# Odd layer schedule: projection halves of the sample chunk split into quarters, with the matching changes in the TensorE, ScalarE and VectorE loops

A Trainium2 kernel in raw Bass, reviewed for correctness before it was run.

## The reference

~~~python
import math
import jax
import jax.numpy as jnp
from jax import lax
import numpy as np
D_MODEL = 1024
BATCH = 1
SEQ = 1024
DEPTH = 2
DEC_BATCH = 8
DEC_SEQ = 8
PAST_LEN = 8192
PAGE_SIZE = 128
N_EVEN = (DEPTH + 1) // 2
N_ODD = DEPTH // 2
RET_HEADS = 4
RET_DK = D_MODEL // 16
RET_DV = D_MODEL // 8
RET_KEY = RET_HEADS * RET_DK
RET_VALUE = RET_HEADS * RET_DV
RET_CHUNK = 128
ROPE_BASE = 10000.0
LRU_WIDTH = D_MODEL // 2
LRU_BLOCKS = 8
LRU_BLOCK = LRU_WIDTH // LRU_BLOCKS
CONV_W = 4
LRU_C = 8.0
GLA_HEADS = 4
GLA_KEY = D_MODEL // 2
GLA_VALUE = D_MODEL
GLA_DK = GLA_KEY // GLA_HEADS
GLA_DV = GLA_VALUE // GLA_HEADS
GLA_RANK = 16
GLA_TAU = 16.0
GLA_CHUNK = 64
D_FF = 4 * D_MODEL
EPS = 1e-6
EVEN_IN = 2 * RET_KEY + 2 * RET_VALUE + 2 * LRU_WIDTH
EVEN_SPLITS = (RET_KEY, 2 * RET_KEY, 2 * RET_KEY + RET_VALUE, 2 * RET_KEY + 2 * RET_VALUE,
               2 * RET_KEY + 2 * RET_VALUE + LRU_WIDTH)
EVEN_MIX = RET_VALUE + LRU_WIDTH
ODD_IN = 2 * GLA_KEY + 2 * GLA_VALUE + GLA_RANK
ODD_SPLITS = (GLA_KEY, 2 * GLA_KEY, 2 * GLA_KEY + GLA_VALUE, 2 * GLA_KEY + 2 * GLA_VALUE)
kernel_name = 'hybrid_retention_rglru_gla_decode_step'
def rmsnorm(x, g):
    xf = x.astype(jnp.float32)
    y = xf * lax.rsqrt(jnp.mean(xf * xf, axis=-1, keepdims=True) + EPS)
    return (y * g.astype(jnp.float32)).astype(x.dtype)
def head_rms(x):
    return x * lax.rsqrt(jnp.mean(x * x, axis=-1, keepdims=True) + EPS)
def rope(x, pos):
    half = x.shape[-1] // 2
    inv = ROPE_BASE ** (-jnp.arange(half, dtype=jnp.float32) / half)
    ang = pos.astype(jnp.float32)[:, None] * inv[None, :]
    cos = jnp.cos(ang)[None, :, None, :]
    sin = jnp.sin(ang)[None, :, None, :]
    x1, x2 = x[..., :half], x[..., half:]
    return jnp.concatenate([x1 * cos - x2 * sin, x1 * sin + x2 * cos], axis=-1)
def retention_chunked(q, k, v, s0):
    B, T, H, _ = q.shape
    C = math.gcd(T, RET_CHUNK)
    n = T // C
    lg = jnp.log1p(-jnp.exp2(-5.0 - jnp.arange(H, dtype=jnp.float32)))
    idx = jnp.arange(C, dtype=jnp.float32)
    rel = idx[:, None] - idx[None, :]
    decay_mask = jnp.where(rel[None] >= 0, jnp.exp(jnp.maximum(rel, 0.0)[None] * lg[:, None, None]), 0.0)
    q_decay = jnp.exp((idx + 1.0)[:, None] * lg[None, :])
    k_decay = jnp.exp((C - 1.0 - idx)[:, None] * lg[None, :])
    chunk_decay = jnp.exp(C * lg)
    def split(a):
        return a.reshape(B, n, C, H, a.shape[-1]).transpose(1, 0, 2, 3, 4)
    def step(s, blk):
        qc, kc, vc = blk
        scores = jnp.einsum('bihd,bjhd->bhij', qc, kc) * decay_mask[None]
        o = (jnp.einsum('bhij,bjhe->bihe', scores, vc)
             + jnp.einsum('bihd,bhde->bihe', qc * q_decay[None, :, :, None], s))
        s = (s * chunk_decay[None, :, None, None]
             + jnp.einsum('bjhd,bjhe->bhde', kc * k_decay[None, :, :, None], vc))
        return s, o
    s, o = lax.scan(step, s0, (split(q), split(k), split(v)))
    return o.transpose(1, 0, 2, 3, 4).reshape(B, T, H, -1), s
def gla_chunked(q, k, v, log_a, s0):
    B, T, H, _ = q.shape
    C = math.gcd(T, GLA_CHUNK)
    n = T // C
    causal = jnp.tril(jnp.ones((C, C), dtype=bool))
    def split(a):
        return a.reshape(B, n, C, H, a.shape[-1]).transpose(1, 0, 2, 3, 4)
    def step(s, blk):
        qc, kc, vc, gc = blk
        b = jnp.cumsum(gc, axis=1)
        diff = b[:, :, None] - b[:, None, :]
        w = jnp.exp(jnp.where(causal[None, :, :, None, None], diff, -jnp.inf))
        scores = jnp.einsum('bihd,bjhd,bijhd->bhij', qc, kc, w)
        o = (jnp.einsum('bhij,bjhe->bihe', scores, vc)
             + jnp.einsum('bihd,bhde->bihe', qc * jnp.exp(b), s))
        b_last = b[:, -1]
        s = (s * jnp.exp(b_last)[..., None]
             + jnp.einsum('bjhd,bjhe->bhde', kc * jnp.exp(b_last[:, None] - b), vc))
        return s, o
    s, o = lax.scan(step, s0, (split(q), split(k), split(v), split(log_a)))
    return o.transpose(1, 0, 2, 3, 4).reshape(B, T, H, -1), s
def causal_conv(x, buf, w, bias):
    T = x.shape[1]
    full = jnp.concatenate([buf, x], axis=1)
    out = bias[None, None, :] + full[:, 0:T] * w[0]
    for i in range(1, CONV_W):
        out = out + full[:, i:i + T] * w[i]
    return out, full[:, -(CONV_W - 1):]
def rg_lru(x, h0, reset, w_a, b_a, w_i, b_i, lam):
    B, T, W = x.shape
    xb = x.reshape(B, T, LRU_BLOCKS, LRU_BLOCK)
    r = jax.nn.sigmoid(jnp.einsum('btnc,ncd->btnd', xb, w_a.astype(jnp.float32)).reshape(B, T, W) + b_a.astype(jnp.float32))
    i = jax.nn.sigmoid(jnp.einsum('btnc,ncd->btnd', xb, w_i.astype(jnp.float32)).reshape(B, T, W) + b_i.astype(jnp.float32))
    log_a = -LRU_C * r * jax.nn.softplus(-lam.astype(jnp.float32))
    a = jnp.exp(log_a)
    mult = jnp.where(reset[None, :, None], 1.0, jnp.sqrt(-jnp.expm1(2.0 * log_a)))
    b = mult * (i * x)
    b = b.at[:, 0].add(a[:, 0] * h0)
    def combine(lhs, rhs):
        a1, b1 = lhs
        a2, b2 = rhs
        return a1 * a2, a2 * b1 + b2
    _, h = lax.associative_scan(combine, (a, b), axis=1)
    return h, h[:, -1]
def even_mixer(h, pos, ret_s, lru_h, conv_buf, w_in, w_out, conv_w, conv_b, w_a, b_a, w_i, b_i, lam):
    B, T, _ = h.shape
    proj = (h @ w_in).astype(jnp.float32)
    q, k, v, g, xr, xg = jnp.split(proj, EVEN_SPLITS, axis=-1)
    q = rope(q.reshape(B, T, RET_HEADS, RET_DK), pos)
    k = rope(k.reshape(B, T, RET_HEADS, RET_DK), pos) * (RET_DK ** -0.5)
    v = v.reshape(B, T, RET_HEADS, RET_DV)
    ret_o, ret_new = retention_chunked(q, k, v, ret_s.astype(jnp.float32))
    ret_out = jax.nn.silu(g) * head_rms(ret_o).reshape(B, T, RET_VALUE)
    xc, conv_new = causal_conv(xr, conv_buf.astype(jnp.float32), conv_w.astype(jnp.float32), conv_b.astype(jnp.float32))
    hr, lru_new = rg_lru(xc, lru_h.astype(jnp.float32), pos == 0, w_a, b_a, w_i, b_i, lam)
    lru_out = hr * jax.nn.gelu(xg)
    mix = jnp.concatenate([ret_out, lru_out], axis=-1).astype(h.dtype) @ w_out
    return mix, ret_new.astype(ret_s.dtype), lru_new.astype(lru_h.dtype), conv_new.astype(conv_buf.dtype)
def odd_mixer(h, gla_s, w_in, w_gate2, b_gate, norm_w, w_out):
    B, T, _ = h.shape
    proj = (h @ w_in).astype(jnp.float32)
    q, k, v, r, glr = jnp.split(proj, ODD_SPLITS, axis=-1)
    q = q.reshape(B, T, GLA_HEADS, GLA_DK) * (GLA_DK ** -0.5)
    k = k.reshape(B, T, GLA_HEADS, GLA_DK)
    v = v.reshape(B, T, GLA_HEADS, GLA_DV)
    gate_logit = glr @ w_gate2.astype(jnp.float32) + b_gate.astype(jnp.float32)
    log_a = (jax.nn.log_sigmoid(gate_logit) / GLA_TAU).reshape(B, T, GLA_HEADS, GLA_DK)
    o, s_new = gla_chunked(q, k, v, log_a, gla_s.astype(jnp.float32))
    o = head_rms(o) * norm_w.astype(jnp.float32)
    mix = (jax.nn.silu(r) * o.reshape(B, T, GLA_VALUE)).astype(h.dtype) @ w_out
    return mix, s_new.astype(gla_s.dtype)
def trunk(x, pos, ret_s, lru_h, conv_buf, gla_s, norm_mix, norm_mlp, norm_final,
          w_in_even, w_out_even, conv_w, conv_b, lru_w_a, lru_b_a, lru_w_i, lru_b_i, lru_lambda,
          w_in_odd, gla_w_gate2, gla_b_gate, gla_norm, w_out_odd, w_up, w_down):
    rets, lrus, convs, glas = [], [], [], []
    for layer in range(DEPTH):
        h = rmsnorm(x, norm_mix[layer])
        if layer % 2 == 0:
            e = layer // 2
            m, rs, lh, cb = even_mixer(h, pos, ret_s[e], lru_h[e], conv_buf[e], w_in_even[e], w_out_even[e],
                                       conv_w[e], conv_b[e], lru_w_a[e], lru_b_a[e], lru_w_i[e], lru_b_i[e],
                                       lru_lambda[e])
            rets.append(rs)
            lrus.append(lh)
            convs.append(cb)
        else:
            o = layer // 2
            m, gs = odd_mixer(h, gla_s[o], w_in_odd[o], gla_w_gate2[o], gla_b_gate[o], gla_norm[o], w_out_odd[o])
            glas.append(gs)
        x = x + m
        h = rmsnorm(x, norm_mlp[layer])
        x = x + jnp.square(jax.nn.relu(h @ w_up[layer])) @ w_down[layer]
    y = rmsnorm(x, norm_final)
    return y, jnp.stack(rets), jnp.stack(lrus), jnp.stack(convs), jnp.stack(glas)
def setup_inputs(seed: int = 0) -> dict:
    key = jax.random.key(seed)
    ks = jax.random.split(key, 28)
    def nrm(k, shape, scale):
        return jax.random.normal(k, shape, jnp.float32) * scale
    radius = jax.random.uniform(ks[20], (N_EVEN, LRU_WIDTH), jnp.float32, 0.9, 0.999)
    return {
        'x_prompt': nrm(ks[0], (BATCH, SEQ, D_MODEL), 1.0),
        'x_sample': nrm(ks[1], (DEC_BATCH, DEC_SEQ, D_MODEL), 1.0),
        'state_ret': nrm(ks[2], (N_EVEN, DEC_BATCH, RET_HEADS, RET_DK, RET_DV), 0.1),
        'state_lru': nrm(ks[3], (N_EVEN, DEC_BATCH, LRU_WIDTH), 0.5),
        'state_conv': nrm(ks[4], (N_EVEN, DEC_BATCH, CONV_W - 1, LRU_WIDTH), 1.0),
        'state_gla': nrm(ks[5], (N_ODD, DEC_BATCH, GLA_HEADS, GLA_DK, GLA_DV), 0.1),
        'norm_mix': 1.0 + nrm(ks[6], (DEPTH, D_MODEL), 0.02),
        'norm_mlp': 1.0 + nrm(ks[7], (DEPTH, D_MODEL), 0.02),
        'norm_final': 1.0 + nrm(ks[8], (D_MODEL,), 0.02),
        'w_in_even': nrm(ks[9], (N_EVEN, D_MODEL, EVEN_IN), D_MODEL ** -0.5),
        'w_out_even': nrm(ks[10], (N_EVEN, EVEN_MIX, D_MODEL), EVEN_MIX ** -0.5),
        'conv_w': nrm(ks[11], (N_EVEN, CONV_W, LRU_WIDTH), CONV_W ** -0.5),
        'conv_b': nrm(ks[12], (N_EVEN, LRU_WIDTH), 0.02),
        'lru_w_a': nrm(ks[13], (N_EVEN, LRU_BLOCKS, LRU_BLOCK, LRU_BLOCK), LRU_BLOCK ** -0.5),
        'lru_b_a': nrm(ks[14], (N_EVEN, LRU_WIDTH), 0.02),
        'lru_w_i': nrm(ks[15], (N_EVEN, LRU_BLOCKS, LRU_BLOCK, LRU_BLOCK), LRU_BLOCK ** -0.5),
        'lru_b_i': nrm(ks[16], (N_EVEN, LRU_WIDTH), 0.02),
        'lru_lambda': jnp.log(radius) - jnp.log1p(-radius),
        'w_in_odd': nrm(ks[17], (N_ODD, D_MODEL, ODD_IN), D_MODEL ** -0.5),
        'gla_w_gate2': nrm(ks[18], (N_ODD, GLA_RANK, GLA_KEY), GLA_RANK ** -0.5),
        'gla_b_gate': nrm(ks[19], (N_ODD, GLA_KEY), 0.02),
        'gla_norm': 1.0 + nrm(ks[21], (N_ODD, GLA_DV), 0.02),
        'w_out_odd': nrm(ks[22], (N_ODD, GLA_VALUE, D_MODEL), GLA_VALUE ** -0.5),
        'w_up': nrm(ks[23], (DEPTH, D_MODEL, D_FF), D_MODEL ** -0.5),
        'w_down': nrm(ks[24], (DEPTH, D_FF, D_MODEL), 0.5 * D_FF ** -0.5),
    }
def reference(x_prompt, x_sample, state_ret, state_lru, state_conv, state_gla,
              norm_mix, norm_mlp, norm_final, w_in_even, w_out_even, conv_w, conv_b,
              lru_w_a, lru_b_a, lru_w_i, lru_b_i, lru_lambda,
              w_in_odd, gla_w_gate2, gla_b_gate, gla_norm, w_out_odd, w_up, w_down):
    n_p = x_prompt.shape[0]
    dt = x_prompt.dtype
    pos_prompt = jnp.arange(x_prompt.shape[1], dtype=jnp.int32)
    pos_sample = PAST_LEN + jnp.arange(x_sample.shape[1], dtype=jnp.int32)
    ret0 = jnp.zeros((N_EVEN, n_p, RET_HEADS, RET_DK, RET_DV), dt)
    lru0 = jnp.zeros((N_EVEN, n_p, LRU_WIDTH), dt)
    conv0 = jnp.zeros((N_EVEN, n_p, CONV_W - 1, LRU_WIDTH), dt)
    gla0 = jnp.zeros((N_ODD, n_p, GLA_HEADS, GLA_DK, GLA_DV), dt)
    y_prompt, ret_p, lru_p, conv_p, gla_p = trunk(
        x_prompt, pos_prompt, ret0, lru0, conv0, gla0, norm_mix, norm_mlp, norm_final,
        w_in_even, w_out_even, conv_w, conv_b, lru_w_a, lru_b_a, lru_w_i, lru_b_i, lru_lambda,
        w_in_odd, gla_w_gate2, gla_b_gate, gla_norm, w_out_odd, w_up, w_down)
    y_sample, ret_s, lru_s, conv_s, gla_s = trunk(
        x_sample, pos_sample, state_ret, state_lru, state_conv, state_gla, norm_mix, norm_mlp, norm_final,
        w_in_even, w_out_even, conv_w, conv_b, lru_w_a, lru_b_a, lru_w_i, lru_b_i, lru_lambda,
        w_in_odd, gla_w_gate2, gla_b_gate, gla_norm, w_out_odd, w_up, w_down)
    return (y_prompt, y_sample, ret_p, ret_s, lru_p, lru_s, conv_p, conv_s, gla_p, gla_s)
_drawn_inputs = setup_inputs
def setup_inputs(seed=0):
    import zlib
    import numpy as np
    out = dict(_drawn_inputs(seed))
    spreads = {}
    factors = {'norm_mlp': 2.972,
     'norm_final': 2.987,
     'lru_b_a': 8.0,
     'lru_b_i': 7.286,
     'gla_b_gate': 6.762,
     'gla_norm': 6.558}
    for name, (base, spread) in spreads.items():
        noise = np.random.default_rng([zlib.crc32(name.encode()), seed]).standard_normal(out[name].shape)
        drawn = base * np.exp(spread * noise) if base else spread * noise
        out[name] = jnp.asarray(drawn.astype(out[name].dtype))
    for name, factor in factors.items():
        out[name] = (out[name] * factor).astype(out[name].dtype)
    return out
~~~

## The kernel before

This version passed the check below.

Parts that the change does not touch are left out, as marked.

~~~python
from contextlib import ExitStack
import numpy as np
import concourse.bass as bass
from concourse import mybir
ALU = mybir.AluOpType
ACT = mybir.ActivationFunctionType
AX = mybir.AxisListType
F32 = mybir.dt.float32
F32R = mybir.dt.float32r
U32 = mybir.dt.uint32
P = 128
D = 1024
KT = D // P
SEQ = 1024
NS, LS = 8, 8
TS = NS * LS
T = SEQ + TS
PAST = 8192
EPS = 1e-6
GROUPS = [(0, 384), (384, 384), (768, T - 768)]
ENDS = [(0, 416), (416, 416), (832, T - 832)]
CH = 128
CHUNKS = [(c * CH, CH) for c in range(SEQ // CH)] + [(SEQ, TS)]
LAST = len(CHUNKS) - 1
RH, RDK, RDV = 4, 64, 128
HALF = RDK // 2
GH, GDK, GDV = 4, 128, 256
LT = 4
LEVELS = 7
FINE = 4
SPLIT = 4
SLEVELS = 3
TAU = 16.0
FF = 4 * D
FCH = 4
NFC = FF // (FCH * P)
N_EVEN_IN = 20
N_OUT = 8
N_MLP = 2 * FF // P
N_ODD_IN = 25
B_EVEN_IN = 0
B_EVEN_OUT = B_EVEN_IN + N_EVEN_IN
B_MLP0 = B_EVEN_OUT + N_OUT
B_ODD_IN = B_MLP0 + N_MLP
B_ODD_OUT = B_ODD_IN + N_ODD_IN
B_MLP1 = B_ODD_OUT + N_OUT
N_STEPS = B_MLP1 + N_MLP
MLP_BODY = ([("up", 1, j) for j in range(4)] + [("down", 0, j) for j in range(4)]
            + [("up", 2, j) for j in range(4)] + [("down", 1, j) for j in range(4)])
MLP_HEAD = [("up", 0, j) for j in range(4)]
MLP_TAIL = [("up", 7, j) for j in range(4)] + [("down", 6, j) for j in range(4)] + [("down", 7, j) for j in range(4)]
MLP_TURNS = (NFC - 2) // 2
HT = T // 2
BN = HT // 2
KORD = (0, 2, 1, 3)
BLOCKS = NFC - 1
PRODUCTS = (("A11", 0, 6, True), ("S1", 1, 0, True), ("S3", 2, 2, True), ("S2", 4, 4, True),
            ("S4", 6, 0, False), ("A12", 5, 6, False), ("A22", 3, 2, False))
LAST_BANK = ((4, 5, 0), (1, 6, 7))
LAST_AFTER = ((2, 2, 1), (1, 0, 0))
END_BANK = (4, 5, 0, 1, 6, 2, 3)
SECOND = (B_EVEN_IN + 1, B_MLP0 + 1, B_ODD_IN + 1, B_MLP1 + 1)
MS_BANK = (6, 7, 6)
APART = tuple(range(B_EVEN_IN + 9, B_EVEN_IN + 16, 2))
EARLY = (B_EVEN_IN + 2, 0)
APART_G2 = B_ODD_OUT
HIGH_BY_ACT = range(B_ODD_IN + 2, B_ODD_IN + 24)
def second(n):
    return isinstance(n, int) and n in SECOND
def apart(n):
    return isinstance(n, int) and n in APART
def early(n, g):
    return isinstance(n, int) and (n, g) == EARLY
def ms_bank(r, g):
    return MS_BANK[g] if r else 6
C_NORM = 0
C_CW = 40
C_CB = 56
C_BA = 60
C_BI = 64
C_LAM = 68
C_BG = 72
C_GN = 76
N_PRM = 78
A_ID, A_MASK, A_MASKS = 0, 128, 640
A_DQ, A_DQS, A_DK, A_DKS = 896, 1024, 1088, 1216
A_OH, A_GC = 1280, 1288
N_CSA = 1292
G_ID, G_MASK = 0, P
G_MASKS = G_MASK + CH + FINE * CH // 2
G_OH = G_MASKS + TS + SLEVELS * TS // 2
G_RS = G_OH + NS
N_CSG = G_RS + TS
N_CST = max(N_CSA, N_CSG)
EORDER = [0, 1, 2, 3, 4, 5, LAST, 6, 7]
NORM_BANK = (3, 4, 5, 7)
LOGS = "natural_log_exp_and_others"
def even_schedule():
# ... lines 99 to 109 left out
    for k, c in enumerate(EORDER):
# ... lines 111 to 131 left out
        else:
            s += [("RB", c), ("RBU", c), ("RN1", 2), ("RHL", 6), ("RHL", 7), ("RLL", 3)]
    assert not halves
    s += [("RNM", 2, h) for h in range(RH)] + [("RT",)]
    return s
# ... lines 137 to 143 left out
UNITS = odd_units()
UNIT_AT = {u: n for n, u in enumerate(UNITS)}
ORDER = [0, 1, 2, 3, 4, 5, 8, 6, 7]
PLACES = [(h, c) for h in range(GH) for c in ORDER]
PAIRS = NS // 2
CU_BANK = (7, 5, 7, 5)
def fillers(h):
# ... lines 151 to 154 left out
    else:
        own = groups(("q", h + 1), ("k", h + 1)) + (groups(("r", h - 1)) if h else [])
        own += groups(("v", h + 1, 0), ("v", h + 1, 1))
        counts = [1, 2, 1, 2, 1, 1, 3, 2, 2] if h else [1, 1, 1, 1, 1, 1, 2, 2, 2]
    assert len(own) == sum(counts)
    return [[own.pop(0) for _ in range(n)] for n in counts]
def prepare(e, turn):
# ... lines 162 to 170 left out
def odd_schedule():
    S = lambda unit: [("S", UNIT_AT[unit], g) for g in range(3)]
    low, q0, k0, v0, v1 = (S(u) for u in UNITS[:5])
    s = low + q0[:1] + [("GL",)] + q0[1:] + k0[:1] + [("L", 0, 0), ("L", 0, 1)] + k0[1:2] + [("SPA", 0, 0, 1), ("L", 0, 2)]
    s += k0[2:] + [("SPD", 0, 0, 1), ("SPA", 0, 1, 3)] + v0[:1]
    first = [part for turn in range(3) for part in prepare(0, turn)]
    s += first[0] + first[1] + v0[1:2] + first[2] + [("SPD", 0, 1, 3)] + v0[2:] + first[3] + v1[:1] + first[4]
    s += [("L", 1, 0), ("L", 1, 1)] + v1[1:2] + first[5]
    s += [("A", 0, 0), ("A2", 0, 0), ("L", 1, 2)] + v1[2:] + prepare(1, 0)[0] + prepare(1, 0)[1] + [("SPA", 1, 0, 1)]
    for h in range(GH):
        fill = fillers(h)
        for p, c in enumerate(ORDER):
            k = 9 * h + p
            e = 3 * h + p // 3
            turn = (p + 1) % 3
            prep = prepare(e + 2 if turn == 0 else e + 1, turn)
            last = k == len(PLACES) - 1
            half = [("S", u, g, part) for u, g in fill[p] for part in range(2)]
            take = lambda n: [half.pop(0) for _ in range(min(n, len(half)))]
            soft = lines = None
            if h < GH - 1:
                soft = {2: 0, 5: 1, 8: 2}.get(p)
                lines = {1: 0, 4: 1, 7: 2}.get(p) if h else None
            if not last:
                s += (take(1) if p == 8 else []) + [("A",) + PLACES[k + 1]] + take(1)
                s.append(("A2",) + PLACES[k + 1])
                if lines is not None:
                    s.append(("L", h + 1, lines))
                if k + 1 == len(PLACES) - 1:
                    s += [("MIX", 0), ("MIX", 1)]
            if soft is not None:
                s.append(("SPD", h + 1, soft, soft + 1))
                if h == 0 and soft < 2:
                    s.append(("SPA", 1, soft + 1, soft + 2))
            norm = p % 3 == 0 and e > 0
            if c == LAST:
                if len(half) > 3:
                    s += take(1)
                s.append(("B", h, c))
                for i in range(PAIRS):
                    s += [("CO", h, i), ("CU", h, i)] + take(1)
                    if i == 1:
                        s += prep[0]
                s += half + [("GNM", h, 1)] + prep[1]
            else:
                if last:
                    s += [("MIX", 3), ("MH", 4), ("MH", 5), ("MEH", 6)] + take(2)
                elif not norm or len(half) > 1:
                    s += take(1)
                s += ([] if norm else prep[0]) + [("B", h, c)]
                if last:
                    s += [("GN1", h, 2), ("ML", 4)]
                s += half
                if norm:
                    s += [("GNM",) + divmod(e - 1, 3)] + prep[0]
                s += prep[1]
                if p % 3 == 1 and k > 1:
                    s.append(("GN2",) + divmod(e - 1, 3))
                if k + 1 == len(PLACES) - 1:
                    s.append(("MIX", 2))
            if p % 3 == 2 and not last:
                s.append(("GN1", h, p // 3))
            if lines is not None:
                s.append(("SPA", h + 1, lines, lines + 1))
    s += [("ML", 5), ("MEL", 6), ("MEH", 7), ("GNM", GH - 1, 2), ("GMIX",), ("MEL", 7), ("GN2", GH - 1, 2), ("MT", 6), ("MT", 7)]
    return s
def build(nc, xT, ws, prm_in, csa, csg, cs_in, wla, wli, wg2_in, st_ret, st_lru, st_conv, st_gla,
          yT, retp_o, rets_o, lru_o, conv_o, glap_o, glas_o, x_spill):
    ctx = ExitStack()
    with ctx:
        def sb(name, shape, dt=F32):
            return ctx.enter_context(nc.sbuf_tensor(name, shape, dt))
        def freed(name, shape, dt=F32):
            with nc.sbuf_tensor(name, shape, dt) as t:
                return t
        def sem(name):
            return ctx.enter_context(nc.semaphore(name))
        X = sb("X", [P, 8, T])
        RA0 = freed("RA0", [P, 2, 8, T], F32R)
        GA = freed("GA", [P, 16, T])
        RA1 = sb("RA1", [P, 2, 8, T], F32R)
        EB = freed("EB", [P, 16, T])
        RB = sb("RB", [P, 2, 8, T], F32R)
        WR = sb("WR", [P, 2, 1024])
        WH = sb("WH", [P, 2, 1024], F32R)
        WL = sb("WL", [P, 2, 1024], F32R)
        WS = freed("WS", [P, 2, 768], F32R)
        CST = sb("CST", [P, 1536])
        RS = sb("RS", [P, T])
        FEW = sb("FEW", [P, N_PRM + 4])
        PRM, ZERO, EPST = FEW[:, 0:N_PRM], FEW[:, N_PRM:N_PRM + 2], FEW[:, N_PRM + 2:]
        ONES = sb("ONES", [P, P])
        N_SMALL = 3456
        RAWR = freed("RAWR", [P, 4, T], F32R)
        RAW = freed("RAW", [P, 4, T])
        SMALL = sb("SMALL", [P, N_SMALL + T])
        EV = OD = SMALL[:, 0:N_SMALL]
        TR = SMALL[:, N_SMALL:N_SMALL + T]
        LW = TR[:, 0:1024].rearrange("p (w f n) -> p w f n", w=2, f=4)
        KV, MK = TR[:, 0:768], TR[:, 0:1024]
        block_cols = RA1[:, :, :, :].rearrange("p a t n -> p (a t n)")
        BS = block_cols[:, 0:28 * HT].rearrange("p (s h k n) -> p s h k n", s=7, h=2, k=2)
        S16 = GA[:, 14:16, :].rearrange("p a (b n) -> p (a b) n", b=2)
        H7 = RB[:, 0, 4:8, :]
        SQ2 = GA[:, 4, :]
        SR = EV[:, 0:256].rearrange("p (a d) -> p a d", a=2)
        SC = [EV[:, 256:768], EV[:, 2136:2648]]
        KVT = [KV, EV[:, 1368:2136]]
        KM = [w.rearrange("p (b d) -> p b d", b=2) for w in (EV[0:TS, 2648:3160], EV[0:TS, 768:1280])]
        SM = EV[:, 1024:1368]
        MIXED = [4, 5, 6, 7, 0, 1, 2, 3]
        PS = ctx.enter_context(nc.psum_tensor("PS", [P, 8, 512], F32))
        SQT = TR[:, :]
        CO = SM[:, 0:108].rearrange("p (f s w) -> p f s w", f=4, s=9)
        LO = SM[:, 108:144].rearrange("p (f s) -> p f s", f=4)
        H0 = SM[:, 144:176].rearrange("p (f s) -> p f s", f=4)
        CV = SM[:, 176:272].rearrange("p (f s w) -> p f s w", f=4, s=8)
        LV = SM[:, 272:336].rearrange("p (v f) -> p v f", f=4)
        TM = SM[:, 336:344]
# ... lines 290 to 292 left out
        QW = 4
        QC = 1024 // QW
# ... lines 295 to 363 left out
        RST = [EB[:, 2 + a, 0:NS * P].rearrange("p (b d) -> p b d", b=NS) for a in range(2)]
        KN = EB[:, 14:16, :]
        NB = EB[:, 0:2, :].rearrange("p a t -> p (a t)")[:, 0:RH * 384].rearrange("p (h n) -> p h n", h=RH)
# ... lines 367 to 371 left out
        GLR = GA[:, 6, :]
        gKM = GA[0:TS, 6, 0:NS * GDK].rearrange("p (b d) -> p b d", b=NS)
        gscr = GA[:, 7:16, :].rearrange("p a t -> p (a t)")
        at = [0]
        def take(n):
            at[0] += n
            return gscr[:, at[0] - n:at[0]]
# ... lines 379 to 383 left out
        GDEC = OD[:, 2944:2960]
        gRT = [OD[:, 2560:2944], OD[:, 3072:3456]]
        rounded = RA1[:, :, :, :].rearrange("p a t n -> p (a t n)")[0:96, 7 * T + at[0]:]
        GLH, WGH = rounded[:, 0:T], rounded[:, T:T + GH * GDK]
# ... lines 388 to 395 left out
        RING = [3 * t + g for t in range(8) for g in range(3) if (t, g) not in ((6, 2), (7, 2))]
# ... lines 397 to 433 left out
        N_AHEAD = sum(i[0] == "L" for i in odd[:odd.index(("B", 0, 0))])
# ... lines 435 to 448 left out
        def _(sp):
# ... lines 450 to 461 left out
            for w, src in enumerate((wla, wli)):
                for half in range(2):
                    sp.dma_start(LW[64 * half:64 * (half + 1), w, :, 64 * half:64 * (half + 1)],
                                 src[half]).then_inc(lw_loaded, 16)
            with sp.Fori(1, N_STEPS // 2) as i:
                for slot in range(2):
# ... lines 468 to 481 left out
        def _(pool):
            def parts(n, half, slot, first):
                pool.wait_ge(w_loaded[slot], 16 * half + 16)
                pool.wait_ge(gemm_done, 6 * n - 6)
                for q in range(QW):
# ... lines 487 to 542 left out
            for slot in range(2):
                parts(B_ODD_IN + slot, B_ODD_IN // 2, slot, False)
            with pool.Fori(HIGH_BY_ACT[0] // 2, HIGH_BY_ACT[-1] // 2 + 1) as i:
                for slot in range(2):
                    low_part(2 * i + slot, slot)
            with pool.Fori(HIGH_BY_ACT[-1] // 2 + 1, B_MLP1 // 2 + 2) as i:
                for slot in range(2):
                    parts(2 * i + slot, i, slot, False)
            parts(B_MLP1 + 3, (B_MLP1 + 3) // 2, (B_MLP1 + 3) % 2, False)
            mlp(B_MLP1, 1)
            pool.wait_ge(gemm_done, 6 * (B_MLP1 + 56))
            for j in range(4):
                n = N_STEPS - 4 + j
                pool.wait_ge(w_loaded[n % 2], 16 * (n // 2) + 16)
                nc.gpsimd.tensor_tensor(RB[:, 0, j, 0:1024], WR[:, n % 2, :], ZERO[:, 0:1].to_broadcast([P, 1024]),
                                        ALU.add).then_inc(w_high, QW)
                pool.wait_ge(w_high, QW * (n + 1))
                nc.gpsimd.tensor_tensor(RB[:, 1, j, 0:1024], WR[:, n % 2, :], RB[:, 0, j, 0:1024].bitcast(F32),
                                        ALU.subtract).then_inc(w_split, QW)
        @block.tensor
        def _(pe):
            def mm(out, lhsT, rhs, start, stop):
                return nc.tensor.matmul(out, lhsT, rhs, start=start, stop=stop, skip_group_check=True)
            def group(n, slot, g, src, tiles, w0, o=0, two=False, after_two=False, signal=2, part=None):
                if g == 0 and o == 0 and part != 1:
                    pe.wait_ge(w_split, QW * (n + 1))
                if apart(n) and n == APART[0] and part != 1:
                    pe.wait_ge(gates_read, 6 * LT)
                if not second(n) and not early(n, g) and part != 1:
                    pe.wait_ge(psum_free, bank_free(n, g, o, two, after_two))
                s, size = GROUPS[g]
                out = PS[:, bank(n, g), 0:size]
                for j, k in enumerate(tiles):
                    wh = WH[:, slot, (w0 + j) * P:(w0 + j + 1) * P]
                    wl = WL[:, slot, (w0 + j) * P:(w0 + j + 1) * P]
                    hi, lo = src[:, 0, k, s:s + size], src[:, 1, k, s:s + size]
                    mm(out, wh, hi, j == 0 and part != 1, False)
                    mm(out, wh, lo, False, False)
                    last = mm(out, wl, hi, False, j == len(tiles) - 1 and part != 0)
                if part != 0:
                    last.then_inc(gemm_done, signal)
            def step(n, slot, src, after_two=False, norm=None):
                for g in range(3):
                    group(n, slot, g, src, range(KT), 0, after_two=after_two)
                    if g == 0 and norm is not None:
                        rms_end(norm)
            def first_step(n, src, f, norm=None, after_two=False, order=range(KT), between=None):
                slot = n % 2
                pe.wait_ge(w_split, QW * (n + 1))
                for at, k in enumerate(order):
                    if at == 1 and between is not None:
                        between()
                    if n or at:
                        pe.wait_ge(h_low, 8 * f + at + 1)
                    for g, (s, size) in enumerate(GROUPS):
                        if n == 0 and at == 0:
                            pe.wait_ge(h0_low, g + 1)
                        if at == 0 and n:
                            if bank(n, g) == g:
                                pe.wait_ge(psum_free, bank_free(n, g, 0, False, after_two))
                            else:
                                pe.wait_ge(gsc_masked, len(PLACES) - 1)
                        out = PS[:, bank(n, g), 0:size]
                        wh, wl = WH[:, slot, k * P:(k + 1) * P], WL[:, slot, k * P:(k + 1) * P]
                        hi, lo = src[:, 0, k, s:s + size], src[:, 1, k, s:s + size]
                        mm(out, wh, hi, at == 0, False)
                        mm(out, wh, lo, False, False)
                        last = mm(out, wl, hi, False, at == KT - 1)
                        if at == KT - 1:
                            last.then_inc(gemm_done, 2)
                if norm is not None:
                    rms(norm)
            def rms_group(g, r):
# ... lines 616 to 627 left out
            def up_step(n, slot, j, free):
                pe.wait_ge(w_split, QW * (n + 1))
                for g, (s, size) in enumerate(GROUPS):
# ... lines 631 to 637 left out
                    for k in range(KT):
                        wh, wl = WH[:, slot, k * P:(k + 1) * P], WL[:, slot, k * P:(k + 1) * P]
                        hi, lo = RB[:, 0, k, s:s + size], RB[:, 1, k, s:s + size]
                        mm(out, wh, hi, k == 0, False)
                        mm(out, wh, lo, False, False)
                        last = mm(out, wl, hi, False, k == KT - 1)
                    last.then_inc(gemm_done, 2)
            def down_blocks(n, slot, j, layer, sig, made):
# ... lines 646 to 780 left out
            for item in even:
# ... lines 782 to 819 left out
                elif kind == "RA":
# ... lines 821 to 833 left out
                    if before("RCU", item):
                        pe.wait_ge(s_updated, state(LAST, PAIRS - 1, 0) + 1)
                    for a in range(2):
                        last = nc.tensor.transpose(PS[0:n, 3, 128 * a:128 * (a + 1)], EB[:, 12 + a, s:s + n], ident)
# ... lines 838 to 878 left out
                elif kind == "RCO":
# ... lines 880 to 883 left out
                    for b in (2 * i, 2 * i + 1):
                        for j in range(2):
                            last = mm(by_head[:, 2 * j:2 * j + 2, LS * b:LS * (b + 1)], RST[j][:, b, :],
                                      X[:, 2 * j:2 * j + 2, SEQ + LS * b:SEQ + LS * (b + 1)], False, b == NS - 1 and j == 1)
                    if i == PAIRS - 1:
                        last.then_inc(o_done, 1)
                elif kind == "RCU":
# ... lines 891 to 928 left out
                                                    start=True, stop=True)
                        continue
                    keys = both if v else gK(h)[:, s:s + n]
                    at = n + n // 2 * v
                    out = flat[0:n, at:at + n // 2].rearrange("p (b n) -> p b n", n=1 << v)
                    last = nc.tensor.matmul(out, keys, halves(both, v)[1], start=True, stop=True)
                return last
            ident = CST[:, G_ID:G_ID + P]
            for item in odd:
                kind = item[0]
                if kind == "S":
                    u, g = item[1:3]
                    n = B_ODD_IN + u
                    if len(item) == 4:
                        half = range(KT // 2 * item[3], KT // 2 * (item[3] + 1))
                        group(n, n % 2, g, RB, half, half[0], part=item[3])
                    elif u > 0:
                        group(n, n % 2, g, RB, range(KT), 0)
                        if u == 1 and g == 0:
                            rms_end(2)
                    elif g == 0:
                        first_step(n, RB, 3, 2, after_two=True)
                elif kind == "L":
                    h, g = item[1:]
                    s, size = GROUPS[g]
                    i = nth(*item) - 1
                    pe.wait_ge(gl_ready, 2)
                    if i < 2:
                        pe.wait_ge(rs_log, 3 * 3)
                    elif i < N_AHEAD:
                        pe.wait_ge(lg_read, i - 1)
                    else:
                        pe.wait_ge(gs_updated, updates_before(item))
                        pe.wait_ge(gn_log, ahead("GNM", *item))
                    nc.tensor.matmul(PS[:, lg_bank(i), 0:size], WGH[:, GDK * h:GDK * (h + 1)], GLH[:, s:s + size],
                                     start=True, stop=True).then_inc(lg_done, 1)
                elif kind == "A":
# ... lines 966 to 976 left out
                    if c == 7:
                        pe.wait_ge(gs_updated, update(h, LAST, PAIRS - 1) + 1)
                    nc.tensor.transpose(PS[0:n, 5, 0:128], gKD[e % 2][:, loc:loc + n], ident)
                    for v in range(2):
# ... lines 981 to 990 left out
                elif kind == "B":
# ... lines 992 to 1016 left out
                    last.then_inc(go_done, 1)
                    if ahead("GNM", *item):
                        pe.wait_ge(gn_log, ahead("GNM", *item))
                    if ahead("L", *item):
                        pe.wait_ge(lg_read, ahead("L", *item))
# ... lines 1022 to 1035 left out
                elif kind == "CU":
                    h, i = item[1:]
                    kvt = gKVT[place(h, LAST) % 2]
                    if i == 0:
                        pe.wait_ge(gkm_built, h + 1)
                        pe.wait_ge(gn_log, ahead("GNM", *item))
                    if i == 1:
                        pe.wait_ge(gkv_copied, place(h, LAST) + 2)
# ... lines 1044 to 1048 left out
                elif kind == "GNM":
                    h, g = item[1:]
                    size = GROUPS[g][1]
                    if (h, g) != (GH - 1, 2):
                        pe.wait_ge(gn_sum, 3 * h + g + 1)
                        pe.wait_ge(gs_updated, update(h, LAST, PAIRS - 2) + 1 if g == 1 else updates_before(item))
                        nc.tensor.matmul(PS[:, 7, 0:size], ONES[:, :], gSQ[:, 0:size], start=True, stop=True).then_inc(gn_ms, 1)
            def last_head_sum():
# ... lines 1057 to 1070 left out
        def _(act):
# ... lines 1072 to 1076 left out
            A = nc.scalar.activation
# ... lines 1078 to 1109 left out
            def mlp(n0, layer, f, gain, norm):
# ... lines 1111 to 1114 left out
                def combine(n, squared, made, q):
# ... lines 1116 to 1123 left out
                    A(BS[:, 3:5, 0, q, :], pair_of(RAW[:, 2 * q + 1, :]), ACT.Copy).then_inc(bs_high, 1)
                def first_weights(n, half, slot):
                    act.wait_ge(w_loaded[slot], 16 * half + 16)
                    act.wait_ge(gemm_done, 6 * n - 6)
                    A(WH[:, slot, :], WR[:, slot, :], ACT.Copy).then_inc(wa_high, 1)
                def sum_weights(slot, j, sig):
# ... lines 1130 to 1138 left out
                    A(WS[:, 0, 0:512], WR[:, slot, 0:512], ACT.Copy).then_inc(w_high, QW)
                def up(n, half, slot, j, squared, made, sig):
                    if j % 2 == 0:
                        combine(n, squared, made, j // 2)
# ... lines 1143 to 1148 left out
                    squares(n, j, range(1, 3))
                def down(n, half, slot, j, sig, between=None):
                    if j < 3:
                        first_weights(n + 1, half, 1 - slot)
# ... lines 1153 to 1258 left out
            for item in even:
# ... lines 1260 to 1277 left out
                elif kind == "L2":
# ... lines 1279 to 1285 left out
                    if f == LT - 1:
                        act.wait_ge(l2_done, LT)
                        act.dma_start(EB[:, 12:14, :], cs_in).then_inc(cs_loaded, 16)
                        act.dma_start(lru_o, LO).then_inc(stored, 16)
                        act.dma_start(conv_o, CO).then_inc(stored, 16)
                elif kind == "DECAY":
                    act.wait_ge(decay_done, 1)
# ... lines 1293 to 1309 left out
                elif kind == "RA":
# ... lines 1311 to 1315 left out
                    if k > 1:
                        then = EORDER[k - 2]
                        act.wait_ge(o_done, k - 1)
                        act.wait_ge(u_done, state(then, PAIRS - 1, 1) + 1)
                    A(kv[0:n, 0:256].rearrange("p (h a i) -> p a h i", h=RH, a=2),
                      PS[0:n, 3, 0:256].rearrange("p (a h i) -> p a h i", h=RH, a=2), ACT.Copy).then_inc(kv_copied, 1)
                    act.wait_ge(kv_turned, 2 * k + 2)
                    A(kv[0:n, 256:768], PS[0:n, 4, :], ACT.Copy).then_inc(kv_copied, 1)
                elif (kind == "RB" and item[1] < LAST) or item == ("RCO", PAIRS - 1):
                    c = item[1] if kind == "RB" else LAST
                    k = EORDER.index(c)
                    s, n = CHUNKS[c]
# ... lines 1328 to 1361 left out
                elif kind == "RES":
                    act.wait_ge(kv_turned, 2 * len(EORDER))
                    for m in range(4):
                        act.dma_start(EB[:, 4 + m, :], xT[m]).then_inc(xr_loaded[m], 16)
                elif kind == "RT":
# ... lines 1367 to 1370 left out
                    for h in range(RH):
                        act.wait_ge(mix_done, h + 1)
                        A(RA1[:, 0, h, 768:T], X[:, h, 768:T], ACT.Copy).then_inc(h_high, 1)
                    act.wait_ge(s_updated, 2 * PAIRS + 8)
                    act.dma_start(retp_o, SR[:, :, :].rearrange("p a d -> p (a d)")).then_inc(stored, 16)
            act.wait_ge(sc_done, len(EORDER))
            for m in range(4, KT):
                act.dma_start(EB[:, 8 + m, :], xT[m]).then_inc(xr_loaded[m], 16)
            act.wait_ge(rs_stored, 32)
            act.wait_ge(stored, 48)
            outputs(B_EVEN_OUT, 2, 1, 1)
            mlp(B_MLP0, 0, 3, 2, 2)
            act.dma_start(WG2, wg2_in).then_inc(g_loaded, 16)
            act.dma_start(CST[:, 0:N_CSG], csg).then_inc(csg_loaded, 16)
            def next_high(n):
                act.wait_ge(w_loaded[n % 2], 16 * (n // 2) + 16)
                act.wait_ge(gemm_done, 6 * n - 6)
                A(WH[:, n % 2, :], WR[:, n % 2, :], ACT.Copy).then_inc(w_high, QW)
            for item in odd:
                kind = item[0]
                if kind == "S" and item[2] == 0 and item[3:] != (1,) and B_ODD_IN + item[1] + 1 in HIGH_BY_ACT:
                    next_high(B_ODD_IN + item[1] + 1)
                if kind == "GL":
                    act.wait_ge(g_loaded, 16)
                    A(WGH, WG2, ACT.Copy).then_inc(gl_high, 1)
                    act.wait_ge(psum_free, made(("low",)))
                    A(GLH, GLR[0:96, :], ACT.Copy).then_inc(gl_high, 1)
                elif kind == "SPA":
                    h, g0, g1 = item[1:]
                    cols = slice(GROUPS[g0][0], GROUPS[g1 - 1][0] + GROUPS[g1 - 1][1])
                    logs()
                    act.wait_ge(lg_read, nth("L", h, g1 - 1))
                    link(A(gB(h)[:, cols], gSP(h)[:, cols], ACT.Abs))
                    link(A(gB(h)[:, cols], gB(h)[:, cols], ACT.Exp, scale=-1.0))
                    A(gB(h)[:, cols], gB(h)[:, cols], ACT.Ln, bias=EPST[:, 1:2]).then_inc(lg_soft, 1)
                elif kind == "DE":
# ... lines 1407 to 1439 left out
                elif kind == "A":
# ... lines 1441 to 1444 left out
                    if k > 1:
                        then = PLACES[k - 2]
                        act.wait_ge(go_done, k - 1)
                        act.wait_ge(gu_done, update(*then, pair=PAIRS - 1) + 1)
                    A(gKVT[k % 2][0:n, :], PS[0:n, 5, 0:384], ACT.Copy).then_inc(gkv_copied, 1)
                    if c == 3:
# ... lines 1451 to 1453 left out
                    if c == 1 and h:
                        act.wait_ge(gs_updated, update(h - 1, 7) + 1)
                        act.dma_start(glap_o[h - 1], gST).then_inc(gp_stored, 16)
                elif (kind == "B" and item[2] < LAST) or (kind == "CO" and item[2] == PAIRS - 1):
                    h = item[1]
                    c = item[2] if kind == "B" else LAST
# ... lines 1460 to 1464 left out
                    if c == 6:
                        act.wait_ge(gs_updated, update(h, LAST, PAIRS - 1) + 1)
                        act.dma_start(glas_o[h], gSB).then_inc(gsb_stored, 16)
                elif kind == "GN1":
                    h, g = item[1:]
                    s, size = GROUPS[g]
                    act.wait_ge(go_copied, 9 * h + 3 * (g + 1))
                    if h or g:
                        act.wait_ge(gn_done, 3 * h + g)
                    A(gSQ.rearrange("p (v t) -> p v t", v=2)[:, :, 0:size], X[:, 2 * h:2 * h + 2, s:s + size],
                      ACT.Square).then_inc(gn_sq, 1)
                elif kind == "GNM":
                    h, g = item[1:]
                    size = GROUPS[g][1]
                    other(ACT.Ln)
                    act.wait_ge(gn_ms, 3 * h + g + 1)
                    A(gSQ[:, 0:size], PS[:, 7, 0:size], ACT.Ln, bias=EPST[:, 0:1], scale=1.0 / GDV).then_inc(gn_log, 1)
                    logs()
                    act.wait_ge(gn_log, 3 * h + g + 1)
                    A(gSQ[:, 0:size], gSQ[:, 0:size], ACT.Exp, scale=-0.5).then_inc(gn_rs, 1)
                elif kind == "S" and item[3:] != (0,):
                    u, g = item[1:3]
                    if UNITS[u][0] == "r":
                        other(ACT.Silu)
                        act.wait_ge(psum_free, made(UNITS[u], g))
                        dst = odd_dst(u, g)
                        A(dst, dst, ACT.Silu).then_inc(r_silu, 1)
                elif kind in ("MIX", "MH"):
                    k = item[1]
                    if k == 0:
                        act.wait_ge(gsc_done, len(PLACES))
                        act.wait_ge(gkv_turned, len(PLACES))
                        act.wait_ge(gu_done, update(GH - 1, LAST, PAIRS - 1) + 1)
                        act.wait_ge(gmix_done, 18)
                    high(4, k, RA1, None)
                elif kind == "MEH":
# ... lines 1501 to 1521 left out
        def _(dve):
            V = nc.vector
# ... lines 1524 to 1532 left out
            def low(f, k, dst, gain, at=None, counts=1):
                dve.wait_ge(h_high, 8 * f + (k if at is None else at) + 1)
                hi = dst[:, 0, k, :].bitcast(F32)
                if gain is None:
                    V.tensor_tensor(dst[:, 1, k, :], X[:, k, :], hi, ALU.subtract).then_inc(h_low, 1)
                else:
                    V.scalar_tensor_tensor(dst[:, 1, k, :], X[:, k, :], prm(C_NORM + 8 * gain + k), hi,
                                           ALU.mult, ALU.subtract).then_inc(h_low, counts)
            def add_square(r, k, SQ):
# ... lines 1542 to 1564 left out
            def mlp(n0, layer, f, gain, norm):
# ... lines 1566 to 1572 left out
                def combine(made, q):
# ... lines 1574 to 1580 left out
                    dve.wait_ge(bs_high, made + 2)
                    lower(slice(5, 7), pair_of(second)).then_inc(bs_low, 1)
                    dve.wait_ge(bs_low, made + 2)
                    V.tensor_tensor(b11, b12, b11, ALU.subtract).then_inc(bs_t, 1)
# ... lines 1585 to 1592 left out
                    dve.wait_ge(bs_high, made + 4)
                    lower(slice(3, 5), pair_of(second)).then_inc(bs_low, 1)
                    dve.wait_ge(bs_low, made + 4)
                def block_low(k):
                    dve.wait_ge(a_high, 4 * layer + k + 1)
                    V.tensor_tensor(RAWR[:, k, :], RAW[:, k, :], H7[:, k, :].bitcast(F32), ALU.subtract).then_inc(a_low, 1)
                def piece_s16(j, part):
                    x = X[:, 2 * j, HT:T] if part == 0 else X[:, 2 * j + 1, HT * (part - 1):HT * part]
                    step(V.tensor_tensor(x, x, S16[:, j, :], ALU.add))
# ... lines 1602 to 1698 left out
            OUT_AT = [(0, 0, 0, 0, 0), (0, 2, 4, 6, 8), (0, 0, 1, 2, 3)]
# ... lines 1700 to 1792 left out
            for item in even:
# ... lines 1794 to 1902 left out
                elif kind == "RCU":
                    i, j = item[1:]
                    u = state(LAST, i, j)
                    dve.wait_ge(u_done, u + 1)
                    for half in range(2):
                        rows = slice(64 * half, 64 * (half + 1))
                        pair = PS[rows, NORM_BANK[(2 * i + j) % RH], :].rearrange("p (b n) -> p b n", b=2)[:, :, 128 * half:128 * (half + 1)]
                        last = V.scalar_tensor_tensor(RST[j][rows, 2 * i:2 * i + 2, :], RST[j][rows, 2 * i:2 * i + 2, :],
                                                      CST[rows, A_GC + 2 + j:A_GC + 3 + j], pair, ALU.mult, ALU.add)
                        if half == 0:
                            step(last)
                    settle()
                    last.then_inc(s_updated, 1)
                    if j == 1 and i + 2 < PAIRS:
                        mask_keys(i + 2)
                elif kind == "RN2":
# ... lines 1919 to 1955 left out
                    late_low(2)
                    late_low(3)
            dve.wait_ge(h_low, 16)
            outputs(B_EVEN_OUT, 0, 2, 1, 1, lambda m: m + (4 if m < 4 else 8))
            mlp(B_MLP0, 0, 3, 2, 2)
            def gate(j):
                t, g = j // 3, j % 3
                dve.wait_ge(r_silu, j + 1)
                r = odd_dst(UNIT_AT[("r", t)], g)
                V.tensor_tensor(X[:, t, grp(g)], X[:, t, grp(g)], r, ALU.mult).then_inc(gmix_done, 1)
            dve.wait_ge(square_used, 7 * 3)
            step(V.memset(MK[:, :], 0.0))
            waiting = []
            for item in odd:
                kind = item[0]
                if kind == "S" and item[3:] != (0,):
                    u, g = item[1:3]
                    n = B_ODD_IN + u
                    if UNITS[u][0] == "r":
                        j = 3 * UNITS[u][1] + g
                        if j in RING and RING.index(j) > 1:
                            dve.wait_ge(gmix_done, RING.index(j) - 1)
                        project(n, g, odd_dst(u, g), 2)
                        while waiting:
                            gate(waiting.pop(0))
                        if j in RING:
                            waiting.append(j)
                    elif UNITS[u][0] == "q":
                        s, size = GROUPS[g]
                        dve.wait_ge(rs_ready, 3 * 2 + g + 1)
                        dve.wait_ge(gemm_done, 6 * n + 2 * (g + 1))
# ... lines 1987 to 2159 left out
                elif kind == "MT":
                    k = item[1]
                    if k == 6:
                        dve.wait_ge(go_done, len(PLACES))
                        dve.wait_ge(gp_stored, 16 * GH)
                    dve.wait_ge(h_high, 8 * 4 + k + 1)
# ... lines 2166 to 2178 left out
def constants():
    f32 = np.float32
    pos = np.concatenate([np.arange(SEQ), np.tile(PAST + np.arange(LS), NS)]).astype(f32)
    inv = (10000.0 ** (-np.arange(HALF) / HALF)).astype(f32)
    ang = (pos[None, :] * inv[:, None]).astype(f32).astype(np.float64)
    cs = np.stack([np.tile(np.cos(ang), (RH, 1)), np.tile(np.sin(ang), (RH, 1))], 1).astype(f32)
# ... lines 2185 to 2252 left out
def kernel(**inputs):
# ... lines 2254 to 2282 left out
    args = [nc.dram_tensor(k, v.shape, F32, kind="ExternalInput").ap() for k, v in arrays.items()]
    args += [nc.dram_tensor(k, s, F32, kind="ExternalOutput").ap() for k, s in outs.items()]
    args.append(nc.dram_tensor("x_spill", (P, KT, T), F32, kind="Internal").ap())
# ... lines 2286 to 2297 left out
~~~

## The change

In the sample chunk of each head, the projection matmuls that fill TensorE time are cut finer, from half groups of four K-tiles to quarters of two. While quarters are left, one then goes between a `CO` and its `CU`, and another after the `CU`, so TensorE has work during these state updates. `group` learns a middle part that neither opens nor closes the accumulation. The ScalarE and VectorE loops act on a group only at its first or last piece.

~~~diff
--- before.py
+++ after.py
@@ -206,13 +206,15 @@
             if c == LAST:
                 if len(half) > 3:
                     s += take(1)
                 s.append(("B", h, c))
+                quarters = [item + (sub,) for item in half for sub in range(2)]
+                half = []
                 for i in range(PAIRS):
-                    s += [("CO", h, i), ("CU", h, i)] + take(1)
+                    s += [("CO", h, i)] + quarters[2 * i:2 * i + 1] + [("CU", h, i)] + quarters[2 * i + 1:2 * i + 2]
                     if i == 1:
                         s += prep[0]
-                s += half + [("GNM", h, 1)] + prep[1]
+                s += quarters[2 * PAIRS:] + [("GNM", h, 1)] + prep[1]
             else:
                 if last:
                     s += [("MIX", 3), ("MH", 4), ("MH", 5), ("MEH", 6)] + take(2)
                 elif not norm or len(half) > 1:
@@ -563,24 +565,24 @@
         def _(pe):
             def mm(out, lhsT, rhs, start, stop):
                 return nc.tensor.matmul(out, lhsT, rhs, start=start, stop=stop, skip_group_check=True)
             def group(n, slot, g, src, tiles, w0, o=0, two=False, after_two=False, signal=2, part=None):
-                if g == 0 and o == 0 and part != 1:
+                if g == 0 and o == 0 and part in (None, 0):
                     pe.wait_ge(w_split, QW * (n + 1))
-                if apart(n) and n == APART[0] and part != 1:
+                if apart(n) and n == APART[0] and part in (None, 0):
                     pe.wait_ge(gates_read, 6 * LT)
-                if not second(n) and not early(n, g) and part != 1:
+                if not second(n) and not early(n, g) and part in (None, 0):
                     pe.wait_ge(psum_free, bank_free(n, g, o, two, after_two))
                 s, size = GROUPS[g]
                 out = PS[:, bank(n, g), 0:size]
                 for j, k in enumerate(tiles):
                     wh = WH[:, slot, (w0 + j) * P:(w0 + j + 1) * P]
                     wl = WL[:, slot, (w0 + j) * P:(w0 + j + 1) * P]
                     hi, lo = src[:, 0, k, s:s + size], src[:, 1, k, s:s + size]
-                    mm(out, wh, hi, j == 0 and part != 1, False)
+                    mm(out, wh, hi, j == 0 and part in (None, 0), False)
                     mm(out, wh, lo, False, False)
-                    last = mm(out, wl, hi, False, j == len(tiles) - 1 and part != 0)
-                if part != 0:
+                    last = mm(out, wl, hi, False, j == len(tiles) - 1 and part in (None, 1))
+                if part in (None, 1):
                     last.then_inc(gemm_done, signal)
             def step(n, slot, src, after_two=False, norm=None):
                 for g in range(3):
                     group(n, slot, g, src, range(KT), 0, after_two=after_two)
@@ -940,9 +942,13 @@
                     u, g = item[1:3]
                     n = B_ODD_IN + u
                     if len(item) == 4:
                         half = range(KT // 2 * item[3], KT // 2 * (item[3] + 1))
-                        group(n, n % 2, g, RB, half, half[0], part=item[3])
+                        if len(item) == 5:
+                            quarter = half[2 * item[4]:2 * item[4] + 2]
+                            group(n, n % 2, g, RB, quarter, quarter[0], part=item[3] if item[3] == item[4] else 2)
+                        else:
+                            group(n, n % 2, g, RB, half, half[0], part=item[3])
                     elif u > 0:
                         group(n, n % 2, g, RB, range(KT), 0)
                         if u == 1 and g == 0:
                             rms_end(2)
@@ -1387,9 +1393,9 @@
                 act.wait_ge(gemm_done, 6 * n - 6)
                 A(WH[:, n % 2, :], WR[:, n % 2, :], ACT.Copy).then_inc(w_high, QW)
             for item in odd:
                 kind = item[0]
-                if kind == "S" and item[2] == 0 and item[3:] != (1,) and B_ODD_IN + item[1] + 1 in HIGH_BY_ACT:
+                if kind == "S" and item[2] == 0 and item[3:] in ((), (0,), (0, 0)) and B_ODD_IN + item[1] + 1 in HIGH_BY_ACT:
                     next_high(B_ODD_IN + item[1] + 1)
                 if kind == "GL":
                     act.wait_ge(g_loaded, 16)
                     A(WGH, WG2, ACT.Copy).then_inc(gl_high, 1)
@@ -1481,9 +1487,9 @@
                     A(gSQ[:, 0:size], PS[:, 7, 0:size], ACT.Ln, bias=EPST[:, 0:1], scale=1.0 / GDV).then_inc(gn_log, 1)
                     logs()
                     act.wait_ge(gn_log, 3 * h + g + 1)
                     A(gSQ[:, 0:size], gSQ[:, 0:size], ACT.Exp, scale=-0.5).then_inc(gn_rs, 1)
-                elif kind == "S" and item[3:] != (0,):
+                elif kind == "S" and item[3:] in ((), (1,), (1, 1)):
                     u, g = item[1:3]
                     if UNITS[u][0] == "r":
                         other(ACT.Silu)
                         act.wait_ge(psum_free, made(UNITS[u], g))
@@ -1967,9 +1973,9 @@
             step(V.memset(MK[:, :], 0.0))
             waiting = []
             for item in odd:
                 kind = item[0]
-                if kind == "S" and item[3:] != (0,):
+                if kind == "S" and item[3:] in ((), (1,), (1, 1)):
                     u, g = item[1:3]
                     n = B_ODD_IN + u
                     if UNITS[u][0] == "r":
                         j = 3 * UNITS[u][1] + g
~~~

## The check

The check is the build for the chip, then a run in the instruction-level simulator with its race detector on. The run must end, and the outputs must be finite and agree with the reference within bounds. The ways it can end:

A. it passes
B. a data race: two accesses to the same memory (SBUF, PSUM or DRAM) that nothing orders, a PSUM bank conflict among them
C. a semaphore race: a wait that different increments can meet, or an increment or clear that is not ordered with a wait and can change what the wait sees
D. deadlock or hang: instructions wait on each other for ever, whether the build finds the cycle, the simulator stops, or the run times out
E. NaN or inf turns up in an output or on the way
F. wrong values: finite, but they differ from the reference by more than the check allows
G. a read of memory that was never written or still holds another tile's data, or an access out of bounds
H. the build refuses the kernel: no space, an operand or instruction that the hardware rules do not allow, or a check of the builder such as low-precision accumulation
I. the chip stops the program with an error

## The review, before the run

**Dispatch on TensorE (least trust).** The schedule builds `quarters = [item + (sub,) for item in half for sub in range(2)]`. A half is `("S", u, g, part)`, so a quarter has length 5. The TensorE loop still opens with `if len(item) == 4:`, and the new `if len(item) == 5:` sits inside that branch, where it can never be true. A quarter therefore falls to `elif u > 0: group(n, n % 2, g, RB, range(KT), 0)`. That is the whole eight-tile group with `part=None`: start set on its first matmul, stop on its last, and `last.then_inc(gemm_done, signal)` with signal 2.

**Trace, head 0, p = 6 (c = LAST).** `counts` gives two groups here, the seventh and eighth of `own`: `v(1,0)` g0 and g1, so four halves. One is taken after `A`. The test `len(half) > 3` fails on the remaining three, so six quarters result:
- g0: (1,0) and (1,1).
- g1: (0,0), (0,1), (1,0) and (1,1).

TensorE runs half 0 of g0 correctly. It then runs g0 in full twice and g1 in full four times. `gemm_done` should rise by 4 over these two groups and rises by 12.

**PSUM bank of g0.** The first full pass brings `gemm_done` to 6n + 2. VectorE's projection waits on `gemm_done` at `6 * n + 2 * (g + 1)`, the form shown in the `q` branch, so that first pass satisfies it. The second pass follows `CU` 0 and writes the same `PS[:, bank(n, g), 0:size]` with start set. Its only guard is `psum_free >= bank_free(n, g, ...)`, the same value the first pass already met, which covers the previous tenant of the bank. VectorE reads the bank at item (1,1), after handling `CU` 0, while TensorE rewrites it with 24 matmuls of 384 columns. Nothing orders the two. The Trainium skill's "PSUM — Partial Sum Buffer" page calls two engines on one bank and quadrant a collision.

**PSUM bank of g1.** The target 6n + 4 is already met by the second pass of g0. VectorE handles g1's (1,1) after `CU` 2, and the fourth pass of g1 comes after that same `CU`. This bank is open in the same way.

**Weights.** `next_high` waits on `gemm_done` at `6 * n - 6`. With the surplus, the wait for unit n + 2 is met before unit n has finished, so `WH` and `WL` of the shared slot can be overwritten under TensorE. This is a second exposure of the same kind, and it comes later.

**Deadlock.** The repeated groups wait for values already reached, and VectorE still frees each bank once, at (1,1). A surplus in `gemm_done` only releases waits early. No cycle appears. The left-out schedule helpers could count `S` items, but the visible ones key on `A`, `B`, `L`, `CU` and `GNM`.

**Semaphore race.** The `gemm_done` increments visible here come from TensorE in program order, so each wait is met by a definite increment, though the wrong one.

**Checked and sound:**
- The flag logic in `group` is right for parts None, 0, 1 and 2: start only for None or 0, stop and signal only for None or 1.
- `part=item[3] if item[3] == item[4] else 2` maps (0,0) to 0, (1,1) to 1 and the middle two to 2. The slice `half[2 * item[4]:2 * item[4] + 2]` and `w0 = quarter[0]` are also right. None of it is reached.
- ScalarE fires `next_high` once per unit, at `()`, `(0,)` or `(0, 0)`.
- VectorE projects, and ScalarE applies Silu, once per group, at `()`, `(1,)` or `(1, 1)`.
- The slices `[2 * i:2 * i + 1]`, `[2 * i + 1:2 * i + 2]` and `[2 * PAIRS:]` use every quarter exactly once.
- Shapes, dtypes and buffers are unchanged, so no new uninitialised read or space problem arises.

**Numerics.** Each full pass computes the right sum. Values go wrong if VectorE reads mid-pass or the weights change underneath, and the race detector should report before any comparison.

Chances: A 1, B 87, C 2, D 3, E 0, F 4, G 1, H 2, I 0.

Forecast: B.

## The result

The version failed with a data race.

~~~text
PsumBankConflict: PSUM bank conflict (core 0): DVE READ(PS) and the earlier PE WRITE(PS) both use PSUM bank 0, partitions 0-31, and nothing orders them: the earlier instruction is PE instruction #7908 and engine DVE is only synchronized with PE instructions through #7886. Two engines may not access one 2048-byte PSUM bank within the same 32-partition quadrant at the same time, reads included and whether or not their bytes overlap (here partitions 0-127 on PE and 0-127 on DVE): the bank is one single-ported RAM per partition and the hardware does not arbitrate. On trn2 the NEFF runs to completion and NRT reports TRAINIUM_NC_ERROR_TYPE_PSUM_COLLISION (NRT_EXEC_COMPLETED_WITH_ERR, code 1004), a colliding read can return corrupted data and a colliding Activation or DVE write is mostly dropped; measured for every pairing of a PE write, an Activation read or write and a DVE read or write in one block, clean across quadrants and across banks. Order the two with a semaphore wait, or put them on different banks. (neuron-cc's scheduler fences such pairs, in a pass concourse does not run; Tile serializes the accesses to each PSUM bank.)
Prior Instruction I-10670 :  PE Matmult out=[dt.float32@PS_set:[[4096, 128], [1, 384]]] in=[dt.float32r@RB_set+7616:[[17408, 128], [1, 384]], dt.float32r@WH_set+1920:[[2048, 128], [1, 128]]] start_tensor_calc=False stop_tensor_calc=False tile_size=(128, 128) tile_position=(0, 0) 
Current Instruction I-24445 : DVE TensorTensor out=[dt.float32@GA_set+4352:[[17408, 128], [1, 384]]] in=[dt.float32@PS_set:[[4096, 128], [1, 384]], dt.float32@RS_set:[[1088, 128], [1, 384]]] op=AluOpType.mult  update:S[psum_free]+=2
  Fil
~~~

## The repair

A later version passed the same check. Against the failing version:

~~~diff
--- before.py
+++ after.py
@@ -935,19 +935,19 @@
                     out = flat[0:n, at:at + n // 2].rearrange("p (b n) -> p b n", n=1 << v)
                     last = nc.tensor.matmul(out, keys, halves(both, v)[1], start=True, stop=True)
                 return last
             ident = CST[:, G_ID:G_ID + P]
             for item in odd:
                 kind = item[0]
                 if kind == "S":
                     u, g = item[1:3]
                     n = B_ODD_IN + u
-                    if len(item) == 4:
+                    if len(item) > 3:
                         half = range(KT // 2 * item[3], KT // 2 * (item[3] + 1))
                         if len(item) == 5:
                             quarter = half[2 * item[4]:2 * item[4] + 2]
                             group(n, n % 2, g, RB, quarter, quarter[0], part=item[3] if item[3] == item[4] else 2)
                         else:
                             group(n, n % 2, g, RB, half, half[0], part=item[3])
                     elif u > 0:
                         group(n, n % 2, g, RB, range(KT), 0)
                         if u == 1 and g == 0:
~~~

## Why

The fault is one condition in TensorE's loop over `odd`. The new schedule makes quarters with `quarters = [item + (sub,) for item in half for sub in range(2)]`, so a quarter is a tuple of length 5. The loop still tests `if len(item) == 4:`, and the new `if len(item) == 5:` stands inside that branch, where it can never hold. Each quarter therefore falls to `elif u > 0:` and runs `group(n, n % 2, g, RB, range(KT), 0)`. That call is a complete group of 24 matmuls with start set, ending in `last.then_inc(gemm_done, signal)` with signal 2.

The first sample chunk is head 0, p = 6. It takes the seventh and eighth groups of `own`, which are g0 and g1 of `v(1,0)`. One half is taken after `A`, and the other three become six quarters. The order is `CO` 0, g0 quarter (1,0), `CU` 0, g0 quarter (1,1), and so on. On TensorE both g0 quarters are full passes.

VectorE projects g0 once, at (1,1). The first pass alone has already raised `gemm_done` to the 6n + 2 that the group needs. VectorE may then read the bank while the second pass writes it. Nothing stops the second pass either. Its `psum_free` wait has the same target as the first pass's, and that target was already met.

The message agrees with this:
- RB offset 7616 is 7 × 1088: high half, tile 7, column 0, hence g0.
- WH offset 1920 is 1024 + 7 × 128: slot 1, tile 7.
- The VectorE instruction reads 384 columns of bank 0, multiplies by `RS` and adds 2 to `psum_free`.
- #7908 lies 22 past #7886. The first matmul of tile 7 is number 3 × 7 + 1 = 22 of a full pass.

So VectorE's knowledge appears to end just before the second pass began. That point is most likely the end of `CU` 0, which VectorE handles first. The lines that would show this are left out, and so is `odd_units`. The head and unit are therefore counted from the schedule and are not printed by the tool. The two addresses alone would also fit a correct last quarter. The distance of 22 and the dispatch exclude that.

The repair changes one line, to `if len(item) > 3:`. Whole groups have length 3 and still take the other branches. Halves and quarters now enter this branch, and the inner length-5 test is live. The four quarters get parts 0, 2, 2, 1 and tiles 0–1, 2–3, 4–5, 6–7. Only part 0 starts, and only part 1 stops and signals. `gemm_done` again rises by 2 once per group, after the last matmul, so VectorE's existing wait covers every write of the group to the bank. This cures the cause: the extra writes are gone and the signal again means that the group is complete.

The rest of the change stays as it was: the flag logic in `group`, the schedule, and the ScalarE and VectorE conditions. None of it was at fault.

The surplus in `gemm_done` (12 instead of 4 over the two groups) also loosened the weight waits such as `act.wait_ge(gemm_done, 6 * n - 6)`. Whether that would have corrupted weights is not run, since the check stopped at the bank conflict.

## On a chip

It would most likely do harm on a chip. The Trainium skill's page "PSUM — Partial Sum Buffer" says that a TensorE write and a VectorE read on one bank and quadrant at the same time raise a collision error, with status 1004 at the end of the run and mostly wrong data for the reader, and the tool message says much the same. By the code, a read during the repeated pass could also catch a sum that has been restarted and is still incomplete.

## The review in hindsight

The review was right about letter, cause and place. The deciding step was to give the quarter tuple a length and take it through the dispatch: "the new `if len(item) == 5:` sits inside that branch, where it can never be true." It then set the first pass's `gemm_done` of 6n + 2 against VectorE's wait and found that the second g0 pass, after `CU` 0, is ordered by nothing. That is the pass the tool's numbers point to.

It also kept apart the parts that were sound, such as the unreached part mapping and the start and stop flags, and the one-line repair bears this out. Its secondary claim, that weights could be overwritten early, follows from the visible waits but was not tested by the run.

## What to carry to other kernels

When a schedule gains a new shape of item, follow that shape through the dispatch of every engine loop, including the outer test around any new branch. A test such as `len(item) == 4` can send longer items silently to the general case. Then count the increments of the completion semaphore per group: a piece that signals as though it were the whole lets a consumer start while the producer is still writing the same PSUM bank.
